# A change to a kernel

A Trainium2 kernel in raw Bass. Each change is traced through the code before it is run; then its result is given, and at the end why.

## The inputs

From the reference program:

~~~python
D_MODEL = 1024
BATCH = 1
SEQ = 256
DEPTH = 2
POOL_WINDOWS = (2, 4, 8, 16)
POOL_GROUP = 128
POOL_WIDTH = POOL_GROUP * len(POOL_WINDOWS)
ATTN_HEADS = 8
HEAD_DIM = 64
ATTN_WIDTH = ATTN_HEADS * HEAD_DIM
MOBA_BLOCK = 256
MOBA_TOPK = 3
Q_CHUNK = 64
RNN_BLOCKS = 10
RNN_BLOCK = 128
RNN_WIDTH = RNN_BLOCKS * RNN_BLOCK
RNN_CONV = 4
RG_C = 8.0
D_FF = 2816
FFN_CONV = 3
EPS = 1e-6
NEG_INF = -1e30
N_EVEN = (DEPTH + 1) // 2
N_ODD = DEPTH // 2
PLE_DIM = 256
Q_BLOCK = 128
MLA_HEADS = 8
MLA_Q_RANK = 256
MLA_KV_RANK = 128
MLA_NOPE = 64
MLA_ROPE = 32
MLA_V = 64
ROPE_THETA = 10000.0
DIFF_HEADS = 4
DIFF_QK = 64
DIFF_V = 128
WIN_HEADS = 8
WIN_KV_HEADS = 2
WIN_GROUP = WIN_HEADS // WIN_KV_HEADS
WIN_HEAD_DIM = 64
WINDOW = 128
N_ALIBI = DIFF_HEADS + WIN_HEADS
N_BRANCH = 3
BRANCH_WIDTH = 512
CONV_WIDTH = 3
IN_COLS = sum(IN_SPLITS)
_drawn_inputs = setup_inputs
def setup_inputs(seed=0):
    out = dict(first_inputs(seed))
    for name, value in second_inputs(seed + 1).items():
        if name != "x":
            out[name + "_2"] = value
    return out
def setup_inputs(seed=0):
    import zlib
    import numpy as np
    out = dict(_drawn_inputs(seed))
    spreads = {}
    factors = {'pa_q_gain': 4.505,
     'pa_k_gain': 4.939,
     'rg_b_a': 8.0,
     'rg_b_x': 8.0,
     'ffn_conv_b': 3.988,
     'g_q_lora_2': 8.0,
     'g_kv_lora_2': 8.0,
     'g_mla_q_2': 8.0,
     'g_mla_k_2': 8.0,
     'g_diff_q_2': 3.311,
     'g_diff_k_2': 3.445,
     'lam_q1_2': 9.197,
     'lam_q2_2': 8.0,
     'lam_k2_2': 5.05,
     'g_diff_out_2': 3.131,
     'g_win_q_2': 8.0,
     'g_win_k_2': 8.0,
     'conv_b_2': 5.702,
     'g_ple_2': 2.692,
     'g_ple_in_2': 7.198}
    for name, (base, spread) in spreads.items():
        noise = np.random.default_rng([zlib.crc32(name.encode()), seed]).standard_normal(out[name].shape)
        drawn = base * np.exp(spread * noise) if base else spread * noise
        out[name] = jnp.asarray(drawn.astype(out[name].dtype))
    for name, factor in factors.items():
        out[name] = (out[name] * factor).astype(out[name].dtype)
    return out
~~~

## The kernel

This version passes the check below. Parts that the changes do not touch are left out, as marked.

~~~python
from contextlib import ExitStack
import concourse.bass as bass
from concourse import mybir
ALU = mybir.AluOpType
ACT = mybir.ActivationFunctionType
AX = mybir.AxisListType
F32 = mybir.dt.float32
F32R = mybir.dt.float32r
I32 = mybir.dt.int32
P = 128
S = 256
D = 1024
DT = D // P
# ... lines 14 to 19 left out
LAM0 = (0.8 - 0.6 * 2.718281828459045 ** (-0.3 * 0), 0.8 - 0.6 * 2.718281828459045 ** (-0.3 * 1))
# ... lines 21 to 25 left out
STAGES = ("pa", "ffn0", "rg", "ffn1", "hy0", "hf0", "ple0", "hy1", "hf1", "ple1")
UNITS = {"pa": 12, "ffn": 33, "rg": 15, "hy": 35, "hf": 33, "ple": 5}
GAIN = {"pa": "norm_mix0", "ffn0": "norm_ffn0", "rg": "norm_mix1", "ffn1": "norm_ffn1", "hy0": "g_mix0", "hf0": "g_ffn0",
# ... lines 29 to 34 left out
def kind(stage):
    return stage.rstrip("01") if stage != "pa" else "pa"
# ... lines 37 to 55 left out
def build(nc, W, XT, CON, CON0, VEC, PW, RW, PE_T, POSR, POSC, LAM, OUT, stages=STAGES):
# ... lines 57 to 59 left out
    with ExitStack() as ctx:
# ... lines 61 to 64 left out
        bank = [ctx.enter_context(nc.psum_tensor(f"bank{i}", [P, 512], F32)) for i in range(8)]
# ... lines 66 to 72 left out
        crs = sb("crs", [P, 3, S])
# ... lines 74 to 77 left out
        h_hi = sb("h_hi", [P, DT, S], F32R)
# ... lines 79 to 81 left out
        pe_hi = sb("pe_hi", [P, 2 * S], F32R)
        pe_lo = sb("pe_lo", [P, 2 * S], F32R)
        con = sb("con", [P, con_w])
        vec = sb("vec", [P, vec_w])
        wide = sb("wide", [P, 24, S])
# ... lines 87 to 91 left out
        geo = sb("geo", [P, 4, S])
# ... lines 93 to 96 left out
        sums = sb("sums", [P, 24, 2])
# ... lines 98 to 102 left out
        posf, half_sin = lg[:, 1, 0:S], lg[:, 1, S:2 * S]
# ... lines 104 to 106 left out
        lamt = small[:, 11:21]
# ... lines 108 to 117 left out
        def v_(name, j=0, w=1):
            a, _ = vec_at[name]
            return vec[:, a + j:a + j + w]
        def pair(t, j):
            return t[:, 2 * j:2 * j + 2, :].rearrange("p a n -> p (a n)")
        names = """con_in x_in vec_in pos_in pa_in pool_in rg_in pe_in out_done
            setup geo_trig geo_ready lam_exp rgc_act rgc_ready
            hi_done lo_done w_used
            x_up sq_ready sq_sum st_done rms_done rinv_done hhi_done h_ready scaled
            acc_done br_up mg_up ple_ev h2hi h2_ready
            grp_done in_ev hst_mm krsq hroot hr_ready bc_done qk_done
            cst_done crms cf_done chi c_ready rope_mm rope_done kro_done
            s_done lp_done exp_done pt_done pt_ev pv_done o_ev od_free od_ss od_root
# ... lines 131 to 137 stand in the diff
        def plus(c, i, k):
            return c if i is None else i * k + c
        class Chain:
            def __init__(self, eng, s):
                self.eng, self.s, self.n, self.i, self.k = eng, sems[s], 0, None, 0
            def __call__(self, ins):
                self.n += 1
                ins.then_inc(self.s, 1)
                self.eng.wait_ge(self.s, plus(self.n, self.i, self.k))
# ... lines 147 to 152 left out
        used = [s for s in STAGES if s in stages]
        first = base[used[0]]
        B = {s: base[s] - first for s in used}
        N_UNITS = min(base[used[-1]] + UNITS[kind(used[-1])] - first + 3, n_units - first)
        NORM = {s: i for i, s in enumerate(used)}
# ... lines 158 to 162 left out
        ples = [s for s in used if kind(s) == "ple"]
# ... lines 164 to 171 left out
        def scaled_before(s):
            return sum(SCALED[kind(a)] for a in used[:used.index(s)])
# ... lines 174 to 179 left out
        LAST = {"pa": [11], "ffn": [32], "rg": [14], "hf": [32], "hy": [26, 28, 30, 34], "ple": [0, 4]}
        gemms = [(s, j) for s in used for j in range(len(LAST[kind(s)]))]
        def acc_ready(eng, s, j, b):
            if b < 3:
                eng.wait_ge(sems["acc_done"], 3 * gemms.index((s, j)) + b + 1)
            else:
                eng.wait_ge(sems["w_used"], B[s] + LAST[kind(s)][j] + 1)
        def acc_free(eng, s, j, b):
# ... lines 188 to 194 stand in the diff
                else:
                    eng.wait_ge(sems["x_up"], 4 * NORM[ps] + b + 1)
        PLAN = {
            "pa": dict(groups=8, parts=0, pairs=[4], maps=8, ogroups=2, opairs=2),
            "hy": dict(groups=30, parts=5, pairs=[4, 3, 6], maps=24, ogroups=8, opairs=6)}
# ... lines 200 to 207 left out
        def nsets(s):
            return sum(len(PLAN[kind(a)]["pairs"]) for a in atts[:atts.index(s)])
        def group_ready(eng, s, e):
            ub = B[s]
            if kind(s) == "pa" or e <= 10:
                eng.wait_ge(sems["w_used"], ub + e + 1)
            elif e in (11, 12, 14, 15, 16):
                eng.wait_ge(sems["grp_done"], total(s, "parts") + {11: 1, 12: 2, 14: 3, 15: 4, 16: 5}[e])
            else:
                eng.wait_ge(sems["w_used"], ub + {13: 11, 17: 12}.get(e, e - 5) + 1)
# ... lines 218 to 272 left out
        def _(sp):
            sp.dma_start(vec[:], VEC).then_inc(sems["vec_in"], 16)
            sp.dma_start(x[:], XT).then_inc(sems["x_in"], 16)
            sp.dma_start(raw[:, 0], W[first]).then_inc(raw_in[0], 16)
            sp.dma_start(con[:], CON).then_inc(sems["con_in"], 16)
            sp.dma_start(raw[:, 1], W[first + 1]).then_inc(raw_in[1], 16)
            sp.dma_start(posr, POSR.broadcast_to([P, S]))\
              .then_inc(sems["pos_in"], 16)
            sp.dma_start(posc, POSC).then_inc(sems["pos_in"], 16)
            sp.dma_start(lamv, LAM.broadcast_to([P, 8 * 64])).then_inc(sems["pos_in"], 16)
            if "pa" in used:
                sp.dma_start(pa_con, CON0).then_inc(sems["pa_in"], 16)
                sp.dma_start(wide[:, 13:15].rearrange("p a n -> p (a n)"), PW).then_inc(sems["pool_in"], 16)
# ... lines 286 to 294 stand in the diff
            link = Chain(act, "act_chain")
            def split(n0, i=None):
                act.wait_ge(raw_in[n0 % NRAW], plus(16 * (n0 // NRAW + 1), i, 48))
                if n0 >= NW:
                    act.wait_ge(sems["w_used"], plus(n0 - NW + 1, i, 6))
                nc.scalar.activation(w_hi[:, n0 % NW], raw[:, n0 % NRAW], ACT.Copy).then_inc(sems["hi_done"], 1)
            def after(n, i=None):
                if i is None:
                    while state["split"] <= min(n + 3, N_UNITS - 1):
                        split(state["split"])
# ... lines 305 to 327 stand in the diff
                    .then_inc(sems["rms_done"], 1)
            def ffn(s):
                f, ub, causal = ffs.index(s), B[s], kind(s) == "ffn"
                cols = f"cf{s[-1]}" if causal else f"cg{s[-1]}"
                nt, tap = (4, 2) if causal else (2, 1)
                T = qk[:, 0:4, :]
                c0 = scaled_before(s)
                def taps(t, s0, i):
                    o = vec_at[cols][0] + 4 * (nt * s0 + t)
# ... lines 337 to 339 left out
                def step(s0, i=None):
# ... lines 341 to 372 left out
                    if s0 and s0 != FF_STEPS - 2:
                        act.wait_ge(sems["w_used"], plus(u + 3, i, 6))
                    nc.scalar.activation(pair(y_hi[:, y_slot(s0)], 0), pair(qk, 3), ACT.Copy).then_inc(sems["yhi"], 1)
                    if s0 and late and s0 != FF_STEPS - 2:
                        after(u + 2, i)
                for s0 in range(3):
                    step(s0)
                with act.Fori(0, LOOPED // 2) as i:
                    step(3, i)
                    step(4, i)
# ... lines 383 to 388 stand in the diff
                    group_ready(act, s, e)
                else:
                    act.wait_ge(sems["scaled"], c)
                b = bank[(total(s, "groups") + e) % 2]
                z = b[:, src]
                if len(dst.shape) == 3:
                    z = z.rearrange("p (a n) -> p a n", a=2)
                last = nc.scalar.activation(dst, z, ACT.Copy)
                if square is not None:
                    last = nc.scalar.activation(square, b[:, src], ACT.Square)
                last.then_inc(sems["in_ev"], 1)
            def token_values(s, e, o, src=0, w=256):
                group_ready(act, s, e)
                act.wait_ge(sems["rinv_done"], NORM[s] + 1)
# ... lines 403 to 419 left out
            def turn(s, u):
# ... lines 421 to 423 left out
                if u[0] == "map":
                    nc.scalar.activation(pt[:, u[1] % 2], src, ACT.Copy).then_inc(sems["pt_ev"], 1)
# ... lines 426 to 428 left out
                else:
                    nc.scalar.activation(ot_tiles(s, u[1]), src, ACT.Copy).then_inc(sems["pt_ev"], 1)
# ... lines 431 to 446 left out
            def branch_input(s, p):
                ub = B[s]
                act.wait_ge(sems["pt_ev"], use_no(s, ("pair", p)) + 1)
                if p >= 2:
                    act.wait_ge(sems["w_used"], ub + 25 + p - 1)
# ... lines 452 to 454 left out
            def attention(s, fillers):
                n = PLAN[kind(s)]["maps"]
                for i in range(n + 1):
# ... lines 458 to 470 left out
                    if kind(s) == "hy" and i == 8:
                        act.wait_ge(sems["od_ss"], hys.index(s) + 1)
# ... lines 473 to 476 left out
            def to_h(s, src, j):
                nc.scalar.activation(pair(h_hi, j), pair(src, j), ACT.Copy).then_inc(sems["h2hi"], 1)
            def pa(s):
# ... lines 480 to 490 left out
                for j in range(2):
                    act.wait_ge(sems["pm_done"], j + 1)
                    for t in range(2):
                        last = nc.scalar.activation(hf[:, 2 * j + t], bank[j][:, t * S:(t + 1) * S], ACT.Copy,
                                                    scale=v_("pool_scale", 2 * j + t))
# ... lines 496 to 503 left out
            def rg_constants():
                link(nc.scalar.activation(rgt[:, 0], lamr, ACT.Abs))
                nc.scalar.activation(rgt[:, 1], rgt[:, 0], ACT.Exp, scale=-1.0).then_inc(sems["rgc_act"], 1)
                act.wait_ge(sems["rgc_act"], 1)
                nc.scalar.activation(rgt[:, 2], rgt[:, 1], ACT.Ln, bias=1.0).then_inc(sems["rgc_act"], 1)
            def rg(s):
# ... lines 510 to 512 left out
                def scaled(u):
                    act.wait_ge(sems["scaled"], c0 + RG_SCALED.index(u) + 1)
# ... lines 515 to 529 left out
                for k in range(RG_STEPS):
# ... lines 531 to 535 left out
                    for t in range(2):
                        last = nc.scalar.activation(qk[:, 6 + t], bank[7][:, t * S:(t + 1) * S], ACT.Tanh, bias=hb(t, 6),
                                                    scale=0.5)
# ... lines 539 to 542 left out
                    for t in range(2):
                        last = nc.scalar.activation(qk[:, 8 + t], qk[:, 4 + t], ACT.Tanh, scale=col(cpos, t),
# ... lines 545 to 548 left out
                    nc.scalar.activation(pair(qk, 7), pair(qk, 6), ACT.Sqrt, scale=0.25).then_inc(sems["rsb"], 1)
# ... lines 550 to 554 left out
                            gelu(k + 1)
                        after(at(f"x{k + 1}"))
                    else:
                        gelu(k)
                        after(at("o3"))
# ... lines 560 to 576 stand in the diff
                        act.wait_ge(sems["cst_done"], 2 * L + 2)
                        for j, (dim, w) in enumerate(((256, 0), (128, 1))):
                            nc.scalar.activation(crs[:, j], bank[6][:, j * S:(j + 1) * S], ACT.Sqrt, bias=eps,
                                                 scale=1.0 / dim).then_inc(sems["crms"], 1)
                    evacuate(s, e, pair(qk, e - 2), set_slot(s, e - 2))
                act.wait_ge(sems["cf_done"], L + 1)
                nc.scalar.activation(y_hi[:, 0].rearrange("p a n -> p (a n)"), ot[:, 0], ACT.Copy)
                nc.scalar.activation(y_hi[:, 1, 0], ot[:, 1, 0:S], ACT.Copy).then_inc(sems["chi"], 1)
# ... lines 585 to 597 left out
                nc.scalar.activation(set_slot(s, 6)[:, 0:S], b[:, 0:S], ACT.Square).then_inc(sems["in_ev"], 1)
# ... lines 599 to 607 left out
                nc.scalar.activation(krs[:, 0:S], cq[:, 3], ACT.Square).then_inc(sems["krsq"], 1)
# ... lines 609 to 614 left out
                for b in range(3):
                    g = wide[:, 8 * b:8 * b + 8].rearrange("p a n -> p (a n)")
# ... lines 617 to 624 left out
                    to_h(s, sq, j)
                for n in range(30, 34):
                    after(ub + n)
            def ple(s):
                L, ub = ples.index(s), B[s]
# ... lines 630 to 646 stand in the diff
                norm(s)
                act.wait_ge(sems["pe_in"], 16 * (ffs_hf.index(s) + 1))
                nc.scalar.activation(pe_hi[:], val[:, 0:512], ACT.Copy).then_inc(sems["pehi"], 1)
                ffn(s)
            act.wait_ge(sems["setup"], 1)
            act.wait_ge(sems["vec_in"], 16)
            if "rg" in used:
                rg_constants()
            for s in used:
                k = kind(s)
                if k == "ffn":
                    if s == "ffn0":
                        act.dma_start(wide[:, 0:10].rearrange("p a n -> p (a n)"), RW).then_inc(sems["rg_in"], 16)
                    norm(s)
                    ffn(s)
                else:
                    {"pa": pa, "rg": rg, "hy": hy, "hf": hf_, "ple": ple}[k](s)
        @block.vector
        def _(dve):
# ... lines 666 to 668 left out
            def split(n0, i=None):
                dve.wait_ge(sems["hi_done"], plus(n0 + 1, i, 6))
                V.tensor_tensor(w_lo[:, n0 % NW], raw[:, n0 % NRAW], w_hi[:, n0 % NW].bitcast(F32), ALU.subtract)\
                    .then_inc(sems["lo_done"], 1)
            def after(n, i=None):
                if i is None:
                    while state["split"] <= min(n + 3, N_UNITS - 1):
                        split(state["split"])
                        state["split"] += 1
                else:
                    split(n + 3, i)
            def low(s, j):
                dve.wait_ge(sems["hhi_done"], 4 * NORM[s] + j + 1)
                for t in (2 * j, 2 * j + 1):
                    last = V.scalar_tensor_tensor(out=h_lo[:, t], in0=x[:, t], scalar=v_(GAIN[s], t),
                                                  in1=h_hi[:, t].bitcast(F32), op0=ALU.mult, op1=ALU.subtract)
                last.then_inc(sems["h_ready"], 1)
# ... lines 686 to 709 stand in the diff
                dve.wait_ge(sems["rinv_done"], k + 1)
            def scale(bk, w=2 * S):
                z = bk[:, 0:w].rearrange("p (a n) -> p a n", a=w // S)
                return V.tensor_tensor(z, z, rinv.unsqueeze(1).broadcast_to([P, w // S, S]), ALU.mult)\
                    .then_inc(sems["scaled"], 1)
            def scale_group(s, e):
                group_ready(dve, s, e)
                scale(bank[(total(s, "groups") + e) % 2], S if kind(s) == "hy" and e == 10 else 2 * S)
            def evacuate(s, e, dst):
                group_ready(dve, s, e)
                z = bank[(total(s, "groups") + e) % 2][:].rearrange("p (a n) -> p a n", a=2)
                V.tensor_tensor(dst, z, rinv.unsqueeze(1).broadcast_to([P, 2, S]), ALU.mult).then_inc(sems["in_ev"], 1)
            def update(s, j):
                for b in range(4):
                    acc_ready(dve, s, j, b)
                    V.tensor_tensor(pair(x, b), pair(x, b), bank[b][:], ALU.add).then_inc(sems["x_up"], 1)
                    onward(s, b)
            def ffn(s):
                f, ub, causal = ffs.index(s), B[s], kind(s) == "ffn"
                cols = f"cf{s[-1]}" if causal else f"cg{s[-1]}"
                nt = 4 if causal else 2
                T = qk[:, 0:4, :]
# ... lines 732 to 740 left out
                def step(s0, i=None):
# ... lines 742 to 744 left out
                    dve.wait_ge(sems["w_used"], plus(u + 1, i, 6))
# ... lines 746 to 757 left out
                    dve.wait_ge(sems["w_used"], plus(u + 2, i, 6))
# ... lines 759 to 914 left out
            def rg(s):
                norm(s)
                at = lambda u: B[s] + RG_ORDER.index(u)
                def gate(k):
                    dve.wait_ge(sems["w_used"], at(f"g{k}") + 1)
                    g = qk[:, 2:4] if k % 2 == 0 else qk[:, 22:24]
                    V.tensor_tensor(g, bank[4][:].rearrange("p (a n) -> p a n", a=2),
                                    rinv.unsqueeze(1).broadcast_to([P, 2, S]), ALU.mult).then_inc(sems["scaled"], 1)
                def branch(k):
                    dve.wait_ge(sems["w_used"], at(f"x{k}") + 1)
# ... lines 925 to 936 left out
                def gates(k):
# ... lines 938 to 942 left out
                    V.scalar_tensor_tensor(out=pair(qk, 6), in0=pair(qk, 6), scalar=1.0, in1=pair(qk, 4),
                                           op0=ALU.add, op1=ALU.mult).then_inc(sems["rm"], 1)
# ... lines 945 to 950 left out
                def out(k):
# ... lines 952 to 956 left out
                    if k >= 2:
                        dve.wait_ge(sems["w_used"], at(f"o{k - 2}") + 1)
# ... lines 959 to 987 left out
            def geometry():
                dve.wait_ge(sems["pos_in"], 48)
                dve.wait_ge(sems["con_in"], 16)
                link(V.tensor_copy(posf, posr))
                link(V.tensor_copy(poscf, posc))
                for q in range(2):
                    V.tensor_scalar(geo[:, q], posf, poscf[:, q:q + 1], None, ALU.subtract)
                    last = V.tensor_scalar(geo[:, 2 + q], posf, -1.0, poscf[:, q:q + 1], ALU.mult, ALU.add)
                link(last)
                link(V.tensor_tensor(pair(geo, 0), pair(geo, 0), pair(geo, 1), ALU.max))
                V.tensor_tensor(c_("win_mask"), c_("win_mask"), pair(geo, 0), ALU.add)
                A, K = geo[:, 2], geo[:, 3]
                link(V.tensor_scalar(A, posf, c_("freq"), None, ALU.mult))
                link(V.tensor_scalar(K, A, 1.0 / TWO_PI, ROUND, ALU.mult, ALU.add))
                link(V.tensor_scalar(K, K, ROUND, None, ALU.subtract))
                for part in TWO_PI_PARTS:
                    link(V.scalar_tensor_tensor(out=A, in0=K, scalar=-part, in1=A, op0=ALU.mult, op1=ALU.add))
                V.tensor_scalar(A, A, PI_LOW, -PI_LOW, ALU.min, ALU.max).then_inc(sems["geo_trig"], 1)
            def cosines():
                dve.wait_ge(sems["geo_trig"], 2)
                link(V.tensor_tensor(half_sin, half_sin, half_sin, ALU.mult))
                V.tensor_scalar(geo[:, 2], half_sin, -2.0, 1.0, ALU.mult, ALU.add).then_inc(sems["geo_ready"], 1)
                dve.wait_ge(sems["geo_ready"], 1)
            def rotate(dst, n, src_bank, rope):
                dve.wait_ge(sems["rope_mm"], rope + 1)
                tmp = lg[:, 0, 0:n * S].rearrange("p (a n) -> p a n", a=n)
                src = src_bank[:, 0:n * S].rearrange("p (a n) -> p a n", a=n)
                C = geo[:, 2].unsqueeze(1).broadcast_to([P, n, S])
                Z = geo[:, 3].unsqueeze(1).broadcast_to([P, n, S])
                V.tensor_tensor(tmp, src, Z, ALU.mult)
                link(V.tensor_tensor(dst, dst, C, ALU.mult))
# ... lines 1019 to 1026 stand in the diff
                    z = lamv.rearrange("p (a b n) -> p a b n", a=4, b=2)
# ... lines 1028 to 1046 stand in the diff
                    for t in tiles:
                        last = V.scalar_tensor_tensor(out=cq[:, t], in0=cq[:, t],
                                                      scalar=v_(f"g_cq{c}", t) if j == 0 else v_(f"g_ckv{c}"),
                                                      in1=crs[:, j], op0=ALU.mult, op1=ALU.mult)
                last.then_inc(sems["cf_done"], 1)
                V.tensor_scalar(crs[:, 2], cq[:, 3], v_(f"g_krope{c}"), None, ALU.mult).then_inc(sems["kro_done"], 1)
# ... lines 1053 to 1057 left out
                for k in range(4):
                    head_norm(s, k, (2 * k, 2 * k + 1), (v_(f"g_diff{c}", 2 * k), v_(f"g_diff{c}", 2 * k + 1)))
# ... lines 1060 to 1070 left out
                rotate(crs[:, 2:3], 1, bank[7], 2 * L).then_inc(sems["kro_done"], 1)
# ... lines 1072 to 1086 left out
                for b in range(3):
                    dve.wait_ge(sems["sig_done"], 3 * L + b + 1)
                    after(ub + 25 + 2 * b)
                    for j in range(4):
                        acc_ready(dve, s, b, j)
                        g = pair(wide, 4 * b + j)
                        V.tensor_tensor(g if b else pair(sq, j), g, bank[j][:], ALU.mult).then_inc(sems["br_up"], 1)
                        if b:
                            dve.wait_ge(sems["br_up"], 12 * L + 4 * b + j + 1)
                            last = V.tensor_tensor(pair(sq, j), pair(sq, j), g, ALU.add)
                            if b == 2:
                                last.then_inc(sems["mg_up"], 1)
                            elif j == 3:
                                link(last)
                    after(ub + 26 + 2 * b)
                for u in range(31, 34):
                    after(ub + u)
# ... lines 1104 to 1129 stand in the diff
                rg_constants()
            dve.wait_ge(sems["x_in"], 16)
            for s in used:
                k = kind(s)
                if k in ("ffn", "hf"):
                    norm(s)
                    ffn(s)
                else:
                    {"pa": pa, "rg": rg, "hy": hy, "ple": ple}[k](s)
        @block.gpsimd
        def _(pool):
            link = Chain(pool, "pool_chain")
            G = nc.gpsimd
            def low(dst, src, hi):
                return G.tensor_tensor(dst, src, hi.bitcast(F32), ALU.subtract)
            def ffn(s):
                f = ffs.index(s)
                with pool.Fori(0, FF_STEPS - 2) as i:
                    pool.wait_ge(sems["yhi"], i + (FF_STEPS * f + 1))
                    low(pair(y_lo[:, 0], 0), pair(qk, 3), pair(y_hi[:, 0], 0)).then_inc(sems["ffy"], 1)
                for s0 in (FF_STEPS - 2, FF_STEPS - 1):
                    a = y_slot(s0)
                    pool.wait_ge(sems["yhi"], FF_STEPS * f + s0 + 1)
                    low(pair(y_lo[:, a], 0), pair(qk, 3), pair(y_hi[:, a], 0)).then_inc(sems["ffy"], 1)
            def to_h(s, src):
                a = atts.index(s)
                for j in range(4):
                    pool.wait_ge(sems["h2hi"], 4 * a + j + 1)
                    low(pair(h_lo, j), pair(src, j), pair(h_hi, j)).then_inc(sems["h2_ready"], 1)
            def pooling(s):
# ... lines 1160 to 1166 left out
                for g in range(4):
                    r = (pool_a if g % 2 == 0 else pool_b)[:, g, 8:8 + S]
                    link(G.tensor_tensor(r, r, pa_con[:, (2 + g) * S:(3 + g) * S], ALU.mult))
                    last = G.tensor_tensor(pool_u[:, g, 8:8 + S], r, pool_u[:, g, 8:8 + S], ALU.subtract)
                last.then_inc(sems["pool_p"], 1)
            if "pa" in used:
                for t in (pool_u, pool_a, pool_b):
                    last = G.memset(t[:, :, 0:8], 0.0)
                link(last)
            for s in used:
# ... lines 1177 to 1180 left out
                elif k in ("ffn", "hf"):
                    if k == "hf":
                        pool.wait_ge(sems["pehi"], ffs_hf.index(s) + 1)
                        low(pe_lo[:], val[:, 0:512], pe_hi[:]).then_inc(sems["pe_ready"], 1)
                    ffn(s)
                elif k == "rg":
# ... lines 1187 to 1192 stand in the diff
                    low(y_lo[:, 0].rearrange("p a n -> p (a n)"), ot[:, 0], y_hi[:, 0].rearrange("p a n -> p (a n)"))
                    low(y_lo[:, 1, 0], ot[:, 1, 0:S], y_hi[:, 1, 0]).then_inc(sems["c_ready"], 1)
                    for p in range(6):
                        pool.wait_ge(sems["bhi"], 6 * L + p + 1)
                        low(y_lo[:, p % 2].rearrange("p a n -> p (a n)"), ot_tiles(s, p), y_hi[:, p % 2].rearrange("p a n -> p (a n)"))\
# ... lines 1198 to 1200 left out
        def _(pe):
            T = nc.tensor
            ones = c_("ones")
            def three(out, w, a, start, stop, **kw):
                T.matmul(out, w[0], a[0], start=start, stop=False, **kw)
                T.matmul(out, w[0], a[1], start=False, stop=False, **kw)
                return T.matmul(out, w[1], a[0], start=False, stop=stop, **kw)
            def cols(n, a, w):
                return w_hi[:, n % NW, a:a + w], w_lo[:, n % NW, a:a + w]
            def unit(n, i=None):
                pe.wait_ge(sems["lo_done"], plus(n + 1, i, 6))
# ... lines 1212 to 1220 left out
            def first_unit(s, out):
                n = B[s]
                unit(n)
                for k in range(8):
                    pe.wait_ge(sems["h_ready"], 4 * NORM[s] + k // 2 + 1)
                    for t in range(2):
                        m = three(out[:, t * S:(t + 1) * S], cols(n, k * 256 + t * 128, 128), (h_hi[:, k], h_lo[:, k]),
                                  k == 0 and t == 0, k == 7, skip_group_check=True)
                m.then_inc(sems["w_used"], 1)
                normed(s)
            def normed(s):
                k = NORM[s]
                if k == 0:
                    pe.wait_ge(sems["con_in"], 16)
                pe.wait_ge(sems["sq_sum"], k + 1)
                for t in range(2):
                    m = T.matmul(bank[6][:, 0:S], ones, sq[:, t], start=t == 0, stop=t == 1)
                if s in atts:
                    for kt in range(2):
                        for t in range(2):
# ... lines 1241 to 1257 stand in the diff
                return [(h_hi[:, 2 * j + k], h_lo[:, 2 * j + k]) for k in range(2)]
            def ffn(s):
                f, ub, causal = ffs.index(s), B[s], kind(s) == "ffn"
                def step(s0, i=None):
                    u = ub + (3 * s0 - 1 if s0 else 0) - (s0 == FF_STEPS - 1)
                    done = lambda c: plus(FF_STEPS * f + s0 + c, i, 2)
                    ba, bb = ff_banks(s0)
                    if s0:
                        unit(u, i)
                        if s0 >= 2:
                            if causal:
                                pe.wait_ge(sems["cvu"], plus(FF_STEPS * causals.index(s) + s0 - 1, i, 2))
# ... lines 1270 to 1272 left out
                        column_tile(u, 1, ba[:, S:2 * S]).then_inc(sems["w_used"], 1)
# ... lines 1274 to 1278 left out
                    elif s0 == 1:
                        pe.wait_ge(sems["rms_done"], NORM[s] + 1)
                    column_tile(u + 1, 0, bb[:, 0:S])
                    column_tile(u + 1, 1, bb[:, S:2 * S]).then_inc(sems["w_used"], 1)
# ... lines 1283 to 1300 left out
            def feature_unit(s, n, e):
# ... lines 1302 to 1304 left out
                column_tile(n, 1, b[:, S:2 * S]).then_inc(sems["w_used"], 1)
            def token_unit(s, n, e):
# ... lines 1307 to 1309 left out
                token_tile(n, 1, 0, 256, b[:, S:2 * S]).then_inc(sems["w_used"], 1)
            def set_stat(s, j, k, tiles, group, first_, last_, before=None):
# ... lines 1312 to 1315 left out
                for a, (sel, t) in enumerate(tiles):
                    end = last_ and a == len(tiles) - 1
# ... lines 1318 to 1365 left out
            def outputs(s, i):
                m = att_maps(s)[i]
                g = total(s, "ogroups") + m["g"]
                if m["slot"] == 0 and m["g"] >= 2:
                    if kind(s) == "hy" and m["g"] - 2 < 4:
                        pe.wait_ge(sems["od_free"], 4 * hys.index(s) + m["g"] - 1)
# ... lines 1372 to 1394 left out
            def half_units(s, n0, e0, count):
                def fill(i):
# ... lines 1397 to 1403 left out
                    if i % 2:
                        m.then_inc(sems["w_used"], 1)
                return fill
            def pa(s):
# ... lines 1408 to 1429 left out
                for j in range(4):
                    pe.wait_ge(sems["h2_ready"], 4 * atts.index(s) + j + 1)
                    onto(s, 0, ub + 8 + j, h_parts(j), j == 0, j == 3)
            def rg(s):
# ... lines 1434 to 1436 left out
                def columns(u, b):
                    unit(at(u))
                    column_tile(at(u), 0, bank[b][:, 0:S])
                    column_tile(at(u), 1, bank[b][:, S:2 * S]).then_inc(sems["w_used"], 1)
                def gate(k):
# ... lines 1442 to 1444 left out
                    pe.wait_ge(sems["scaled"], c0 + RG_SCALED.index(f"g{k - 1}") + 1)
# ... lines 1446 to 1483 left out
            def hy(s):
# ... lines 1485 to 1488 left out
                for e in range(2, 6):
                    feature_unit(s, ub + e, e)
                    if e == 2:
# ... lines 1492 to 1495 left out
                        T.matmul(bank[6][:, S:2 * S], ones, sq[:, 2], start=True, stop=True).then_inc(sems["cst_done"], 1)
# ... lines 1497 to 1500 left out
                T.matmul(bank[7][:, 0:S], c_("perm"), crs[:, 2], start=True, stop=True).then_inc(sems["rope_mm"], 1)
# ... lines 1502 to 1512 left out
                token_tile(ub + 10, 1, 128, 128, b[:, S + 128:2 * S]).then_inc(sems["w_used"], 1)
                pe.wait_ge(sems["c_ready"], L + 1)
                unit(ub + 11)
                for e in range(11, 14):
# ... lines 1517 to 1521 left out
                    m.then_inc(sems["grp_done" if e < 13 else "w_used"], 1)
# ... lines 1523 to 1537 left out
                for kt in range(2):
# ... lines 1539 to 1541 left out
                    m.then_inc(sems["grp_done" if kt == 0 else "w_used"], 1)
# ... lines 1543 to 1552 left out
                for t in range(2):
                    m = T.matmul(bank[7][:, t * S:(t + 1) * S], c_("perm"), qk[:, 17 + t], start=True, stop=True)
# ... lines 1555 to 1558 left out
                for b in range(3):
                    for j in range(2):
# ... lines 1561 to 1564 left out
                            pe.wait_ge(sems["o_ev"], total(s, "opairs") + 6)
                        onto(s, b, ub + 25 + p, y_parts(p % 2), j == 0, j == 1)
                for j in range(4):
                    pe.wait_ge(sems["h2_ready"], 4 * atts.index(s) + j + 1)
                    onto(s, 3, ub + 31 + j, h_parts(j), j == 0, j == 3)
# ... lines 1570 to 1584 stand in the diff
                    ffn(s)
                else:
                    {"pa": pa, "rg": rg, "hy": hy, "ple": ple}[k](s)
def const_table():
    import numpy as np
# ... lines 1590 to 1597 left out
    put("ones", np.ones((P, P)))
# ... lines 1599 to 1662 left out
    for L in range(2):
# ... lines 1664 to 1705 left out
    for L in range(2):
# ... lines 1707 to 1716 left out
    for L in range(2):
# ... lines 1718 to 1749 left out
    args.append(nc.dram_tensor("OUT", (P, DT, S), mb.dt.float32, kind="ExternalOutput").ap())
# ... lines 1751 to 1753 left out
~~~

## The check

Each version is built for the chip and then run in the instruction-level simulator with its race detector on. The run must end, and the outputs must be finite and agree with the reference within bounds. A version can fail by a data race, a semaphore race, a deadlock, NaN or inf, wrong values, a read of memory that it has not written, or a refusal by the build. The simulator fills memory that was never written with NaN and refuses most reads of bytes that still belong to an earlier tile.

## Change 1, to the kernel above

~~~diff
--- before.py
+++ after.py
@@ -131,7 +131,7 @@
             pool_p pm_done psc sig_done bhi b_ready
             tu tg cvu cvg gelu ymul yhi ffy
             rgelu rtx xcv rmm rsig rth rm rsb rgy ryhi ry_ready
-            est_done erms pehi pe_ready
+            est_sum est_done erms ecr e_ready pehi pe_ready
             act_chain dve_chain pool_chain""".split()
         sems = {n: sem(n) for n in names}
         raw_in = [sem(f"raw_in{i}") for i in range(NRAW)]
@@ -188,7 +188,10 @@
             i = gemms.index((s, j))
             if i:
                 ps, pj = gemms[i - 1]
-                if kind(ps) == "hy" and pj < 3:
+                if kind(s) == "ple":
+                    if j:
+                        eng.wait_ge(sems["x_up"], 4 * NORM[s] - 3 + b)
+                elif kind(ps) == "hy" and pj < 3:
                     eng.wait_ge(sems["br_up"], 12 * hys.index(ps) + 4 * pj + b + 1)
                 elif kind(ps) == "ple":
                     eng.wait_ge(sems["ple_ev"], 8 * ples.index(ps) + 4 * pj + b + 1)
@@ -286,9 +289,10 @@
             for n in range(2, N_UNITS):
                 sp.wait_ge(sems["lo_done"], n - 1)
                 sp.dma_start(raw[:, n % NRAW], W[stored(n)]).then_inc(raw_in[n % NRAW], 16)
-            sp.wait_ge(sems["x_up"], 4 * len(used))
-            sp.dma_start(OUT, x[:]).then_inc(sems["out_done"], 16)
-            sp.wait_ge(sems["out_done"], 16)
+            for j in range(4):
+                sp.wait_ge(sems["x_up"], 4 * len(used) - 3 + j)
+                sp.dma_start(OUT[:, 2 * j:2 * j + 2], x[:, 2 * j:2 * j + 2]).then_inc(sems["out_done"], 16)
+            sp.wait_ge(sems["out_done"], 64)
         @block.scalar
         def _(act):
             state = {"split": 0}
@@ -305,23 +309,30 @@
                         state["split"] += 1
                 else:
                     split(n + 3, i)
+            def high(s, j):
+                k = NORM[s]
+                if k == 0:
+                    act.wait_ge(sems["x_in"], 16)
+                else:
+                    act.wait_ge(sems["x_up"], 4 * k + j - 3)
+                for t in (2 * j, 2 * j + 1):
+                    last = nc.scalar.activation(h_hi[:, t], x[:, t], ACT.Copy, scale=v_(GAIN[s], t))
+                last.then_inc(sems["hhi_done"], 1)
             def norm(s, between=None):
                 k = NORM[s]
-                for j in range(4):
-                    if k == 0:
-                        act.wait_ge(sems["x_in"], 16)
-                    else:
-                        act.wait_ge(sems["x_up"], 4 * k + j - 3)
-                    for t in (2 * j, 2 * j + 1):
-                        last = nc.scalar.activation(h_hi[:, t], x[:, t], ACT.Copy, scale=v_(GAIN[s], t))
-                    last.then_inc(sems["hhi_done"], 1)
+                if k and kind(used[k - 1]) == "ple":
+                    after(B[s] - 2)
+                else:
+                    for j in range(4):
+                        high(s, j)
                 if k == 0:
                     after(-3)
+                if between:
+                    after(B[s] - 1)
+                    between()
                 for j in range(4):
                     nc.scalar.activation(pair(sq, j), pair(x, j), ACT.Square).then_inc(sems["sq_ready"], 1)
-                if between:
-                    between()
-                after(B[s] - 1)
+                after(B[s] + (1 if between else -1))
                 act.wait_ge(sems["st_done"], k + 1)
                 w = S + 2 if s in atts else S
                 nc.scalar.activation(rinv_t[:, 0:w], bank[6][:, 0:w], ACT.Sqrt, bias=eps, scale=1.0 / D)\
@@ -383,6 +394,7 @@
                 state["split"] = ub + 3 * (3 + LOOPED) + 2
                 for s0 in range(3 + LOOPED, FF_STEPS):
                     step(s0)
+                after(ub + 31)
             def evacuate(s, e, dst, square=None, src=slice(0, 512)):
                 c = scale_no(s, e)
                 if c is None:
@@ -560,17 +572,16 @@
             def hy(s):
                 L, ub, c = hys.index(s), B[s], s[-1]
                 norm(s)
-                if L == 0:
-                    act.wait_ge(sems["geo_trig"], 1)
-                    nc.scalar.activation(geo[:, 3], geo[:, 2], ACT.Sin)
-                    nc.scalar.activation(half_sin, geo[:, 2], ACT.Sin, scale=0.5).then_inc(sems["geo_trig"], 1)
-                if L == 0:
-                    act.wait_ge(sems["lam_exp"], 1)
-                    nc.scalar.activation(lamt[:, 4:8], lamt[:, 0:4], ACT.Exp).then_inc(sems["lam_exp"], 1)
                 after(ub)
                 evacuate(s, 0, ot[:, 0], pair(sq, 0))
                 after(ub + 1)
                 evacuate(s, 1, ot[:, 1], pair(sq, 1))
+                if L == 0:
+                    act.wait_ge(sems["lam_exp"], 1)
+                    nc.scalar.activation(lamt[:, 4:8], lamt[:, 0:4], ACT.Exp).then_inc(sems["lam_exp"], 1)
+                    act.wait_ge(sems["geo_trig"], 1)
+                    nc.scalar.activation(geo[:, 3], geo[:, 2], ACT.Sin)
+                    nc.scalar.activation(half_sin, geo[:, 2], ACT.Sin, scale=0.5).then_inc(sems["geo_trig"], 1)
                 for e in (2, 3, 4, 5):
                     after(ub + e)
                     if e == 2:
@@ -630,17 +641,22 @@
                 def embedding():
                     for b in range(4):
                         acc_ready(act, s, 0, b)
-                        nc.scalar.activation(pair(wide, b), bank[b][:], ACT.Copy)
-                        nc.scalar.activation(pair(wide, 4 + b), bank[b][:], ACT.Square).then_inc(sems["ple_ev"], 1)
+                        for t in range(2):
+                            nc.scalar.activation(wide[:, 2 * b + t], bank[4 + b][:, t * S:(t + 1) * S], ACT.Copy,
+                                                 scale=v_(f"g_ple{s[-1]}", 2 * b + t))
+                        nc.scalar.activation(pair(wide, 4 + b), bank[4 + b][:], ACT.Square).then_inc(sems["ple_ev"], 1)
                 norm(s, embedding)
-                after(ub)
                 act.wait_ge(sems["est_done"], L + 1)
                 nc.scalar.activation(crs[:, 1], bank[7][:, 0:S], ACT.Sqrt, bias=eps, scale=1.0 / D).then_inc(sems["erms"], 1)
-                for n in range(1, 4):
-                    after(ub + n)
+                after(ub + 2)
+                i = used.index(s) + 1
                 for b in range(4):
                     act.wait_ge(sems["scaled"], scaled_before(s) + b + 1)
                     nc.scalar.activation(pair(wide, 8 + b), bank[b][:], ACT.Sigmoid).then_inc(sems["ple_ev"], 1)
+                    if i < len(used):
+                        if b == 2:
+                            act.wait_ge(sems["w_used"], ub + 5)
+                        high(used[i], b)
             def hf_(s):
                 L = int(s[-1])
                 act.dma_start(val[:, 0:512], PE_T[L]).then_inc(sems["pe_in"], 16)
@@ -686,24 +702,24 @@
             def onward(s, b):
                 i = used.index(s) + 1
                 behind = {0: [], 1: [0], 2: [1], 3: [2, 3]}
-                if kind(s) == "ple":
-                    behind = {0: [], 1: [], 2: [0, 1], 3: [2, 3]}
                 if i < len(used):
                     for j in behind[b]:
                         low(used[i], j)
-            def norm(s):
+            def norm(s, ahead=-2, behind=-1):
                 k = NORM[s]
                 if k == 0:
                     for j in range(4):
                         low(s, j)
                     after(-3)
+                else:
+                    after(B[s] + ahead)
                 dve.wait_ge(sems["sq_ready"], 4 * k + 2)
                 link(V.tensor_tensor(pair(sq, 0), pair(sq, 0), pair(sq, 1), ALU.add))
                 dve.wait_ge(sems["sq_ready"], 4 * k + 3)
                 link(V.tensor_tensor(pair(sq, 0), pair(sq, 0), pair(sq, 2), ALU.add))
                 dve.wait_ge(sems["sq_ready"], 4 * k + 4)
                 V.tensor_tensor(pair(sq, 0), pair(sq, 0), pair(sq, 3), ALU.add).then_inc(sems["sq_sum"], 1)
-                after(B[s] - 1)
+                after(B[s] + behind)
                 dve.wait_ge(sems["rms_done"], k + 1)
                 w = S + 2 if s in atts else S
                 V.reciprocal(rinv_t[:, 0:w], rinv_t[:, 0:w]).then_inc(sems["rinv_done"], 1)
@@ -1019,8 +1035,6 @@
                 return V.tensor_tensor(dst, dst, tmp, ALU.add)
             def hy(s):
                 L, ub, c = hys.index(s), B[s], s[-1]
-                if L == 0:
-                    geometry()
                 norm(s)
                 scale_group(s, 0)
                 if L == 0:
@@ -1028,19 +1042,21 @@
                     link(V.tensor_tensor(lamp, z[:, :, 0], z[:, :, 1], ALU.mult))
                     V.tensor_reduce(lamt[:, 0:4], lamp, AX.X, ALU.add).then_inc(sems["lam_exp"], 1)
                 V.tensor_scalar(nsink, v_(f"sink{c}", 0, 8), -1.0, None, ALU.mult)
-                if L == 0:
-                    cosines()
-                    dve.wait_ge(sems["lam_exp"], 2)
-                    for a in range(2):
-                        link(V.tensor_tensor(lamt[:, 8 + a:9 + a], lamt[:, 4 + 2 * a:5 + 2 * a], lamt[:, 5 + 2 * a:6 + 2 * a],
-                                             ALU.subtract))
-                        link(V.tensor_scalar(lamt[:, 8 + a:9 + a], lamt[:, 8 + a:9 + a], LAM0[a], None, ALU.add))
                 after(ub)
                 scale_group(s, 1)
+                if L == 0:
+                    geometry()
                 after(ub + 1)
                 for e in range(2, 6):
                     scale_group(s, e)
                     after(ub + e)
+                    if L == 0 and e == 2:
+                        cosines()
+                        dve.wait_ge(sems["lam_exp"], 2)
+                        for a in range(2):
+                            link(V.tensor_tensor(lamt[:, 8 + a:9 + a], lamt[:, 4 + 2 * a:5 + 2 * a], lamt[:, 5 + 2 * a:6 + 2 * a],
+                                                 ALU.subtract))
+                            link(V.tensor_scalar(lamt[:, 8 + a:9 + a], lamt[:, 8 + a:9 + a], LAM0[a], None, ALU.add))
                 for j, tiles in ((0, (0, 1)), (1, (2,))):
                     dve.wait_ge(sems["crms"], 2 * L + j + 1)
                     link(V.reciprocal(crs[:, j], crs[:, j]))
@@ -1104,26 +1120,23 @@
                 update(s, 3)
             def ple(s):
                 L, ub = ples.index(s), B[s]
-                norm(s)
-                after(ub)
+                norm(s, -1, 1)
                 dve.wait_ge(sems["erms"], L + 1)
-                link(V.reciprocal(crs[:, 1], crs[:, 1]))
-                for t in range(8):
-                    last = V.scalar_tensor_tensor(out=wide[:, t], in0=wide[:, t], scalar=v_(f"g_ple{s[-1]}", t), in1=crs[:, 1],
-                                                  op0=ALU.mult, op1=ALU.mult)
-                link(last)
-                for u in range(1, 4):
-                    after(ub + u)
-                acc_ready(dve, s, 1, 0)
-                scale(bank[0])
+                V.reciprocal(crs[:, 1], crs[:, 1]).then_inc(sems["ecr"], 1)
+                i = used.index(s) + 1
                 for b in range(4):
-                    if b < 3:
-                        acc_ready(dve, s, 1, b + 1)
-                        scale(bank[b + 1])
+                    acc_ready(dve, s, 1, b)
+                    scale(bank[b])
+                    if b == 0:
+                        after(ub + 2)
+                    elif i < len(used):
+                        low(used[i], b - 1)
                     dve.wait_ge(sems["ple_ev"], 8 * L + 5 + b)
+                    dve.wait_ge(sems["e_ready"], 4 * L + b + 1)
                     link(V.tensor_tensor(pair(wide, 8 + b), pair(wide, 8 + b), pair(wide, b), ALU.mult))
                     V.tensor_tensor(pair(x, b), pair(x, b), pair(wide, 8 + b), ALU.add).then_inc(sems["x_up"], 1)
-                    onward(s, b)
+                if i < len(used):
+                    low(used[i], 3)
             V.memset(eps, EPS).then_inc(sems["setup"], 1)
             dve.wait_ge(sems["vec_in"], 16)
             if "rg" in used:
@@ -1187,6 +1200,18 @@
                     for q in range(RG_STEPS):
                         pool.wait_ge(sems["ryhi"], q + 1)
                         low(pair(y_lo[:, q % 2], 0), pair(qk, 10), pair(y_hi[:, q % 2], 0)).then_inc(sems["ry_ready"], 1)
+                elif k == "ple":
+                    L = ples.index(s)
+                    pool.wait_ge(sems["ple_ev"], 8 * L + 4)
+                    for b in range(1, 4):
+                        last = G.tensor_tensor(pair(wide, 4), pair(wide, 4), pair(wide, 4 + b), ALU.add)
+                        if b < 3:
+                            link(last)
+                    last.then_inc(sems["est_sum"], 1)
+                    pool.wait_ge(sems["ecr"], L + 1)
+                    for b in range(4):
+                        e = wide[:, 2 * b:2 * b + 2]
+                        G.tensor_tensor(e, e, crs[:, 1:2].broadcast_to([P, 2, S]), ALU.mult).then_inc(sems["e_ready"], 1)
                 elif k == "hy":
                     L = hys.index(s)
                     pool.wait_ge(sems["chi"], L + 1)
@@ -1241,17 +1266,32 @@
                             m = T.matmul(bank[6][:, S + kt:S + kt + 1], sq[:, t, kt * P:(kt + 1) * P], ones[:, 0:1],
                                          start=t == 0, stop=t == 1)
                 m.then_inc(sems["st_done"], 1)
-            def onto(s, j, n, act_parts, begin, end, i=None, free=True):
+            def onto(s, j, n, act_parts, begin, end, i=None, free=True, banks=bank[0:4], between=None):
                 unit(n, i)
                 for m in range(8):
+                    if between and m == 4:
+                        between()
                     if begin and m % 2 == 0 and free:
                         acc_free(pe, s, j, m // 2)
                     for k in range(2):
-                        last = three(bank[m // 2][:, (m % 2) * S:(m % 2 + 1) * S], cols(n, k * 1024 + m * 128, 128),
+                        last = three(banks[m // 2][:, (m % 2) * S:(m % 2 + 1) * S], cols(n, k * 1024 + m * 128, 128),
                                      act_parts[k], begin and m % 2 == 0 and k == 0, end and k == 1, skip_group_check=True)
                     if end and m in (1, 3, 5):
                         last.then_inc(sems["acc_done"], 1)
                 last.then_inc(sems["w_used"], 1)
+            def onto_last_two(s, j, n, parts):
+                unit(n)
+                unit(n + 1)
+                for b in range(4):
+                    for u in range(2):
+                        for m in (2 * b, 2 * b + 1):
+                            for k in range(2):
+                                last = three(bank[b][:, (m % 2) * S:(m % 2 + 1) * S], cols(n + u, k * 1024 + m * 128, 128),
+                                             parts[u][k], False, u == 1 and k == 1, skip_group_check=True)
+                        if b == 3:
+                            last.then_inc(sems["w_used"], 1)
+                    if b < 3:
+                        last.then_inc(sems["acc_done"], 1)
             def y_parts(slot):
                 return [(y_hi[:, slot, k], y_lo[:, slot, k]) for k in range(2)]
             def h_parts(j):
@@ -1570,15 +1610,20 @@
             def ple(s):
                 L, ub = ples.index(s), B[s]
                 pe.wait_ge(sems["pe_ready"], L + 1)
-                onto(s, 0, ub, [(pe_hi[:, k * S:(k + 1) * S], pe_lo[:, k * S:(k + 1) * S]) for k in range(2)], True, True)
-                normed(s)
-                pe.wait_ge(sems["ple_ev"], 8 * L + 4)
-                for t in range(8):
-                    m = T.matmul(bank[7][:, 0:S], ones, wide[:, 8 + t], start=t == 0, stop=t == 7)
-                m.then_inc(sems["est_done"], 1)
+                onto(s, 0, ub, [(pe_hi[:, k * S:(k + 1) * S], pe_lo[:, k * S:(k + 1) * S]) for k in range(2)], True, True,
+                     banks=bank[4:8])
+                def sums():
+                    pe.wait_ge(sems["ple_ev"], 8 * L + 4)
+                    normed(s)
+                    pe.wait_ge(sems["est_sum"], L + 1)
+                    for t in range(2):
+                        m = T.matmul(bank[7][:, 0:S], ones, wide[:, 8 + t], start=t == 0, stop=t == 1)
+                    m.then_inc(sems["est_done"], 1)
                 for j in range(4):
                     pe.wait_ge(sems["h_ready"], 4 * NORM[s] + j + 1)
-                    onto(s, 1, ub + 1 + j, h_parts(j), j == 0, j == 3)
+                    if j < 2:
+                        onto(s, 1, ub + 1 + j, h_parts(j), j == 0, False, between=sums if j else None)
+                onto_last_two(s, 1, ub + 3, [h_parts(2), h_parts(3)])
             for s in used:
                 k = kind(s)
                 if k in ("ffn", "hf"):
~~~

### Trace

1. The hunks, in order.
   - Names: `est_sum`, `ecr` and `e_ready` are added.
   - `acc_free`: a new branch for `kind(s) == "ple"`.
   - SP: OUT goes out in four DMAs; `out_done` ends at 64.
   - ACT `high`/`norm`: h_hi, `hhi_done`, the order of weight splits and of `between`.
   - ACT ffn: `after(ub + 31)`.
   - ACT hy: Exp and Sin are moved behind `evacuate` 1.
   - ACT ple: banks 4-7 to wide 0-7 with the gain as scale, and their squares to wide 8-15; `high` of the next stage in the sigmoid loop.
   - DVE `onward`/`norm`: new split points.
   - DVE hy: `geometry` and `cosines` are moved.
   - DVE ple: reciprocal with `ecr`, `low` of the next stage, a wait on `e_ready`.
   - Pool: a ple branch over wide 0-15 and crs[:,1].
   - PE: `banks`/`between` in `onto`, `onto_last_two`, the ple order.

2. Free banks. For ple j=0 `acc_free` waits for nothing. Could banks 4-7 still be read? The hf stage before it ends with down projections that need `ffy`. That follows `yhi` on ACT and the pool subtraction, behind the multiplications that consume the step's conv results. Bank 6 was read before `rms_done`, which PE awaited at s0 == 1. `ff_banks` is left out, but every gate/value bank feeds some y. For j=1 the wait is `4 * NORM[s] - 3 + b`; the previous stage's update of pair b brings x_up to 4*(NORM-1)+b+1, the same number. Both close.

3. Embedding. `onto` with `end` increments `acc_done` after m = 1, 3, 5, so `acc_ready(act, s, 0, b)` releases bank 4+b. Bank 7 waits for w_used ub+1. ACT copies to wide 2b and 2b+1, squares to 8+2b and 9+2b, and ple_ev reaches 8L+4. The sums start with `pe.wait_ge(sems["ple_ev"], 8 * L + 4)`, so banks 6 and 7 are free before the statistics overwrite them.

4. Pool. It waits for ple_ev 8L+4, adds pairs 5, 6 and 7 onto pair 4 (tiles 8, 9), linking all but the last, which increments `est_sum`. PE waits for L+1 and reads wide[:, 8+t] for t = 0, 1: the right tiles. The old sum covered tiles 8-15; the total is equal. ACT's Sqrt waits for est_done, DVE's reciprocal increments `ecr`, and the pool multiplies tiles 0-7. `crs[:, 1:2]` is [P,1,S] and broadcasts to [P,2,S]. All operands are SBUF, as the Trainium skill's PSUM page requires of GpSimd. Product: e * gain * 1/rms, as before, since the square is taken without the gain. DVE waits for 4L+b+1 before reading pair b. Closed.

5. Can the splits and PE block each other in ple? Trips of 6 with 48 per i mean NRAW = 2. NW is unseen, but `after(n)` with NW = 3 makes split(n+3) wait for w_used n+1.
   - ACT `after(B-1)` splits to B+2 and needs w_used B, the end of hf.
   - DVE `after(B-1)` follows, so units B, B+1 and B+2 have both halves.
   - PE runs B, B+1 and the first half of B+2, then `sums`. ACT's Squares give sq_ready and DVE gives sq_sum, without new units.
   - ACT `after(B+1)` splits B+3 and B+4, needing w_used B+2. Unit B+1 ended before the sums, so this is met while PE sits in B+2. DVE's `after(B+1)` gets hi_done B+5 from it.
   - ACT then waits for st_done, from PE. `after(ub+2)` needs w_used ub+3, the end of unit ub+2, which needs only `est_done` behind it.
   No cycle.

6. `onto_last_two`. It needs units B+3 and B+4, both split. Banks 0, 1 and 2 increment acc_done, giving 3 for gemm j=1; the first `onto` calls have end False and add none. At b=3, w_used rises for u=0 and for u=1, ending at ub+5, which is what `acc_ready` waits for with LAST 4. Accumulation starts only in j=0 and continues with start False. Each output gets four units of two K tiles. Closed.

7. Early `high`/`low`. Are h_hi tiles overwritten while PE reads them?
   - high(0) and high(1) touch tiles 0-3, read by units ub+1 and ub+2. x_up for b=0 follows acc_done for bank 0, which comes after both units, and matmuls complete in program order per the Trainium skill's TensorE page.
   - high(2) touches tiles 4, 5, still read for bank 3; ACT waits for `ub + 5` first.
   - DVE low(0) and low(1) run at b = 1, 2; low(2) at b=3 follows `acc_ready(..., 3)`, also ub+5; low(3) is after the loop.
   Closed.

8. The ACT/DVE handshake in that loop. b=0: scale, `after(ub+2)` (ACT issued it before its loop), ple_ev 5, x_up. ACT high(0) waits for that x_up. b=1: scale, low(0) waits for hhi_done from high(0), then ple_ev 6; ACT then sigmoids bank 1. b=2: ACT's w_used wait depends on PE alone. b=3: the same pattern. low reads x after hhi_done, hence after x_up. No cycle.

9. The next stage's PE may start at the first h_ready, now given at b=1 before sigmoid 1. Which bank does hy1's first unit write? The group base is 8+30 = 38, so bank 38 % 2 = 0, already past sigmoid 0, since hhi_done follows it. Group 1 comes after all four h_ready, hence after every sigmoid. Closed.

10. Norm elsewhere. After ple, ACT skips `high` because high(3) already ran and waited for x_up in full, so the Squares read finished x. DVE's extra `after(B-2)` waits for hi_done B+2. ACT reaches that split at latest in `after(B-1)`, after Squares that need only x_up. ACT's `after(ub+31)` needs w_used ub+32, produced by PE from y already issued. The final after the loop runs past the reset of `state["split"]`, so the looped numbering is kept.

11. hy0 reordering. DVE increments lam_exp before `after(ub)`, then scales group 1, then runs geometry. ACT does `evacuate` 1 (scaled is there), Exp, then waits for geo_trig 1. DVE's `after(ub+1)` needs ACT's `after(ub+1)`, which precedes evacuate 1. At e=2, `after(ub+2)` needs ACT past the Sins: geo_trig 1 is already given. cosines gets geo_trig 2 and lam_exp 2. No cycle. The open point is aliasing: `half_sin` lives in lg[:,1], and ACT may write `set_slot(s, 0)` for e=2 while DVE reads it. The definition of `set_slot` and the aliases of posr/lamv are left out. `rotate` uses lg[:,0] as scratch in the same stage, which weakly suggests that the slots are elsewhere. No printed line shows an overlap.

12. Output. SP waits for 4*len-3+j and sends pair j, whose update is final at that count; four DMAs of 16 make 64. Closed.

13. The counts, tile lifetimes and handshakes all close. The riskiest new access is the overwrite of h_hi tiles 4-5 for the next stage, closed by `act.wait_ge(sems["w_used"], ub + 5)`. The remaining risk is the unseen location of the square slots against lg in hy0, and the unseen ffn bank readers. The forecast is a pass.

Verdict before the run: it passes the check (chance of passing: 80 in 100).

### Result

The version passed the check.

## Why change 1 passed

A near version failed with a data race:

~~~text
RaceCondition: Single-core race (core 0)
WRITE(h_hi) without proper synchronization with prior op READ(h_hi) which is PE instruction #8422, but this WRITE is only synchronized with PE instructions through #8413.
Prior Instruction I-13053 :  PE Matmult out=[dt.float32@bank3_set+256:[[512, 128], [1, 256]]] in=[dt.float32r@h_hi_set+1024:[[2048, 128], [1, 256]], dt.float32r@w_lo_set+4992:[[6144, 128], [1, 128]]] start_tensor_calc=False stop_tensor_calc=False tile_size=(128, 128) tile_position=(0, 0) 
[cut]
~~~

From that version to this one:

~~~diff
--- before.py
+++ after.py
@@ -655,4 +655,6 @@
                     nc.scalar.activation(pair(wide, 8 + b), bank[b][:], ACT.Sigmoid).then_inc(sems["ple_ev"], 1)
                     if i < len(used):
+                        if b == 2:
+                            act.wait_ge(sems["w_used"], ub + 5)
                         high(used[i], b)
             def hf_(s):
~~~

The most fragile place is the early build of the next stage's h_hi inside ple. `onto_last_two` finishes banks 0 to 2 with `acc_done`, while bank 3's products still read `h_parts(2)` and `h_parts(3)`, tiles 4 to 7. `high(used[i], 2)` overwrites tiles 4 and 5. Its own x_up wait follows bank 2 only; `act.wait_ge(sems["w_used"], ub + 5)` holds it until unit ub+4 has ended, which is past those reads.

The near version lacks just that wait, and its message fits. The prior read is `h_hi_set+1024`, which is tile 4 at 256 elements a tile. The output `bank3_set+256` is m = 7. In w_lo, 4992 = 2*2048 + 7*128 is slot 2, k = 0, so it is a `w[1], a[0]` product of the first of the two units. The write was ordered only through #8413, the read is #8422. The message does not print the writer's instruction; `high` with b = 2 is the likely one.

high(0) and high(1) need no such wait: units ub+1 and ub+2 precede every `acc_done` of this gemm, and the Trainium skill's TensorE page has matmuls complete in program order. high(3) comes after the same wait. The deciding rule, that a write must be ordered after an earlier read of the same bytes, comes from the message.

The trace in hindsight. Step 7 decided it: it found tiles 4 and 5 "still read for bank 3" and closed them with the `ub + 5` wait, the very line that the near version lacks. Step 2 leaned on the left-out `ff_banks`, step 9 on a group base whose helper is left out, and step 11 on the unseen `set_slot`, with a guess drawn from `rotate`. Step 11 also passed over one moved order: DVE now reads `lamv` before `geometry`, whose `dve.wait_ge(sems["pos_in"], 48)` is the only printed wait on the semaphore of the DMA that fills it; the run reported no race there. The pass settles in the simulator that half_sin and the square slots do not race in hy0, that banks 4 to 7 are free at the start of ple, and that the moved splits do not deadlock. It settles nothing about the chip.

To carry over. When the last units of an accumulation are reordered to finish bank by bank and the next stage's operand is written early, check that each overwritten tile that those units still read waits for the last bank's reads, not only for the bank whose result released the writer.
